# A change to a kernel

A Trainium2 kernel in Tile. Each change is traced through the code before it is run; then its result is given, and at the end why.

## The inputs

From the reference program:

~~~python
D_MODEL = 1024
BATCH = 1
SEQ = 1024
DEPTH = 1
HEAD_DIM = 64
BRANCH_WIDTH = D_MODEL // 2
A_GROUPS = ((128, 1), (512, 4), (2048, 16))
A_HEADS = BRANCH_WIDTH // HEAD_DIM
B_HEADS = BRANCH_WIDTH // HEAD_DIM
B_KV_HEADS = B_HEADS // 4
M_HEADS = 4
M_HEAD_DIM = BRANCH_WIDTH // M_HEADS
N_MEM = 256
GRID_W = 64
ROPE_THETA = 10000.0
Q_BLOCK = 128
NORM_EPS = 1e-6
NEG_INF = -1e30
N_BRANCHES = 3
A_QKV = 3 * len(A_GROUPS) * A_HEADS * HEAD_DIM
B_Q = B_HEADS * HEAD_DIM
B_KV = B_KV_HEADS * HEAD_DIM
M_Q = M_HEADS * M_HEAD_DIM
SPLIT_SIZES = (A_QKV, B_Q, B_KV, B_KV, M_Q, BRANCH_WIDTH, BRANCH_WIDTH, BRANCH_WIDTH, N_BRANCHES * D_MODEL)
IN_WIDTH = A_QKV + B_Q + 2 * B_KV + M_Q + 3 * BRANCH_WIDTH + N_BRANCHES * D_MODEL
kernel_name = 'hybrid_dilated_axial_memory_block'
_drawn_inputs = setup_inputs
def setup_inputs(seed: int = 0) -> dict:
    key = jax.random.key(seed)
    ks = jax.random.split(key, 16)
    nrm = jax.random.normal
    f32 = jnp.float32
    return {
        'x': nrm(ks[0], (BATCH, SEQ, D_MODEL), f32),
        'mem': nrm(ks[1], (BATCH, N_MEM, D_MODEL), f32),
        'g_pre': 1.0 + 0.05 * nrm(ks[2], (DEPTH, D_MODEL), f32),
        'w_in': nrm(ks[3], (DEPTH, D_MODEL, IN_WIDTH), f32) * D_MODEL ** -0.5,
        'b_merge': 0.1 * nrm(ks[4], (DEPTH, N_BRANCHES * D_MODEL), f32),
        'q_norm': 1.0 + 0.05 * nrm(ks[5], (DEPTH, HEAD_DIM), f32),
        'k_norm': 1.0 + 0.05 * nrm(ks[6], (DEPTH, HEAD_DIM), f32),
        'g_mem': 1.0 + 0.05 * nrm(ks[7], (DEPTH, D_MODEL), f32),
        'w_mem_kv': nrm(ks[8], (DEPTH, D_MODEL, 2 * M_Q), f32) * D_MODEL ** -0.5,
        'w_br_a': nrm(ks[9], (DEPTH, BRANCH_WIDTH, D_MODEL), f32) * BRANCH_WIDTH ** -0.5,
        'w_br_b': nrm(ks[10], (DEPTH, BRANCH_WIDTH, D_MODEL), f32) * BRANCH_WIDTH ** -0.5,
        'w_br_m': nrm(ks[11], (DEPTH, BRANCH_WIDTH, D_MODEL), f32) * BRANCH_WIDTH ** -0.5,
        'w_out': nrm(ks[12], (DEPTH, D_MODEL, D_MODEL), f32) * D_MODEL ** -0.5,
        'g_post': 1.0 + 0.05 * nrm(ks[13], (DEPTH, D_MODEL), f32),
    }
def setup_inputs(seed=0):
    import zlib
    import numpy as np
    out = dict(_drawn_inputs(seed))
    spreads = {}
    factors = {'q_norm': 10.486, 'k_norm': 3.782, 'g_mem': 8.0, 'w_br_a': 5.11}
    for name, (base, spread) in spreads.items():
        noise = np.random.default_rng([zlib.crc32(name.encode()), seed]).standard_normal(out[name].shape)
        drawn = base * np.exp(spread * noise) if base else spread * noise
        out[name] = __import__('jax').numpy.asarray(drawn.astype(out[name].dtype))
    for name, factor in factors.items():
        out[name] = (out[name] * factor).astype(out[name].dtype)
    return out
~~~

## The kernel

This version passes the check below. Parts that the changes do not touch are left out, as marked.

~~~python
from contextlib import ExitStack
import numpy as np
import concourse.bass as bass
import concourse.tile as tile
from concourse import mybir
from concourse._compat import with_exitstack
F32 = mybir.dt.float32
R = mybir.dt.float32r
AF = mybir.ActivationFunctionType
OP = mybir.AluOpType
AX = mybir.AxisListType
D = 1024
S = 1024
NT = 8
P = 128
EPS = 1e-6
HD = 64
DIL = (1, 4, 16)
C_ID, C_GP, C_GM, C_BM, C_END = 0, 130, 138, 146, 426
B_COS, B_SIN, B_QN, B_QS, B_KN, B_KS = 0, 512, 170, 234, 298, 362
M_SCALE = 128 ** -0.5
def key_blocks(g):
    if g == 2:
        return [(c, 128) for c in range(0, S, 128)]
    L = S // DIL[g]
    out = []
    for c0 in range(0, S, L):
        out.append((c0, 64))
        out += [(c0 + o, 128) for o in range(64, L - 64, 128)]
        out.append((c0 + L - 64, 64))
    return out
def window(g, T):
    if g == 2:
        return T * 128, T * 128 + 128, 256
    L = S // DIL[g]
    c0 = (T * 128) // L * L
    lo = max(T * 128 - 64, c0)
    hi = min(T * 128 + 192, c0 + L)
    return lo, hi, lo - (T * 128 - 64)
@with_exitstack
def block(ctx: ExitStack, tc: tile.TileContext, x, xT, memT, cst, msk, bcst, tabA, gpost,
          wu, wb, wmem, wbr, wout, out):
    nc = tc.nc
    V, A, G, PE = nc.vector, nc.scalar, nc.gpsimd, nc.tensor
    const = ctx.enter_context(tc.tile_pool(name="const", bufs=1))
    hp = ctx.enter_context(tc.tile_pool(name="hp", bufs=16))
    wp = ctx.enter_context(tc.tile_pool(name="wp", bufs=2))
    ps = ctx.enter_context(tc.tile_pool(name="ps", bufs=1, space=bass.MemoryType.PSUM))
    dram = ctx.enter_context(tc.tile_pool(name="dram", bufs=1, space=bass.MemoryType.DRAM))
    def psd():
        return ps.tile([P, 512], F32, name="d", tag="d", bufs=2)
    bank = {}
    def phase_psum(name, s2=0, s1=0, t=0, o=0):
        assert 2 * s2 + s1 + t + o <= 6
        bank["n"] = (s2, s1, t, o)
        bank["pool"] = tc.tile_pool(name=name, bufs=1, space=bass.MemoryType.PSUM, reuse_waits="tile")
        bank["p"] = bank["pool"].__enter__()
    def end_psum():
        bank["pool"].__exit__(None, None, None)
    def pss():
        return bank["p"].tile([P, 2, 512], F32, name="sc", tag="s2", bufs=bank["n"][0])
    def pss1():
        return bank["p"].tile([P, 512], F32, name="s1", tag="s1", bufs=bank["n"][1])
    def pst():
        return bank["p"].tile([P, 4, 128], F32, name="tr", tag="t", bufs=bank["n"][2])
    def pso():
        return bank["p"].tile([P, 512], F32, name="ov", tag="o", bufs=bank["n"][3])
    phase_psum("ps_m", s1=3, t=2, o=1)
    cs = const.tile([P, C_END], F32, name="cs")
    nc.sync.dma_start(cs, cst)
    ident = cs[:, C_ID:C_ID + 128]
    ones = const.tile([P, 1], F32, name="ones")
    V.memset(ones, 1.0)
    mhalf = const.tile([P, 16], F32, name="mhalf")
    V.memset(mhalf, -0.5)
    rb = const.tile([P, S], F32, name="rb")
    rcol = const.tile([P, NT], F32, name="rcol")
    nrcol = const.tile([P, NT], F32, name="nrcol")
    rsq = const.tile([P, NT], F32, name="rsq")
    hbm = const.tile([P, 24], F32, name="hbm")
    V.tensor_scalar(hbm, cs[:, C_BM:C_BM + 24], 0.5, None, op0=OP.mult)
    def split(dst_h, dst_l, src):
        A.activation(dst_h, src, AF.Copy)
        V.tensor_tensor(dst_l, src, dst_h.bitcast(F32), op=OP.subtract)
    extra = []
    def load_w(src, n=1024):
        if extra:
            extra.append(extra.pop(0))
        raw = (extra[0] if extra else wp).tile([P, 1024], F32, name="wr", bufs=WR)
        nc.sync.dma_start(raw[:, :n], src)
        wh = wp.tile([P, 1024], R, name="wh")
        wl = wp.tile([P, 1024], R, name="wl")
        split(wh[:, :n], wl[:, :n], raw[:, :n])
        k = n // 128
        return (wh[:, :n].rearrange("p (k f) -> p k f", k=k),
                wl[:, :n].rearrange("p (k f) -> p k f", k=k))
    def passes(out_ps, terms):
        n = len(terms)
        for i, (a, b) in enumerate(terms):
            PE.matmul(out_ps, a, b, start=i == 0, stop=i == n - 1)
    def rstd_of(dst, ssq, n, post=None):
        G.tensor_scalar(dst, ssq, 1.0 / n, EPS, op0=OP.mult, op1=OP.add)
        w = dst.shape[-1]
        G.tensor_tensor(dst, dst, mhalf[:, :w], op=OP.pow)
        if post is not None:
            G.tensor_scalar(dst, dst, post, None, op0=OP.mult)
    ctx.enter_context(tc.manual_schedule(engines={mybir.EngineType.PE}))
    hh = [hp.tile([P, S], R, name=f"hh{k}", tag="big") for k in range(8)]
    hl = [hp.tile([P, S], R, name=f"hl{k}", tag="big") for k in range(8)]
    def dense(w, half, dst):
        wh, wl = w
        t = slice(half * 512, half * 512 + 512)
        for k in range(8):
            PE.matmul(dst, wh[:, k, :], hh[k][:, t], start=k == 0, stop=False)
            yield 216
            PE.matmul(dst, wh[:, k, :], hl[k][:, t], start=False, stop=False)
            yield 216
            PE.matmul(dst, wl[:, k, :], hh[k][:, t], start=False, stop=k == 7)
            yield 216
# ... lines 120 to 122 left out
    def prepare(n):
        if n == len(queue) and n in early and n not in ready:
            ready[n] = early[n]()
        if n < len(queue) and n not in ready:
            ready[n] = queue[n][0]()
    done = [0]
    def run_items(count):
        for _ in range(count):
            n = done[0]
            prepare(n)
            prepare(n + 1)
            yield from queue[n][1](ready.pop(n))
            done[0] += 1
    def cost_items(count):
        return sum(q[2] for q in queue[done[0]:done[0] + count])
    def weave(count, att=None, att_cost=0.0, lead=1.0, prio=ATT_PRIO):
# ... lines 139 to 142 left out
        while live_d or live_a:
            if live_d and (not live_a or a / att_cost >= min(1.0, d / dc * lead)):
                try:
                    d += next(dg)
# ... lines 147 to 155 left out
    UNIT = 48 * 216.0
    def add_unit(src, evac):
        def gen(w):
            for half in range(2):
                p = psd()
                yield from dense(w, half, p)
                evac(half, p)
        queue.append((lambda: load_w(src), gen, UNIT))
    fp = {}
    thd = dram.tile([24, P, S], F32, name="thd")
    spilled = set()
    def add_filler(j):
        spilled.add(j)
        def evac(half, p):
            th = fp["p"].tile([P, 512], F32, name="fth", bufs=2)
            V.tensor_tensor(th, p, rb[:, half * 512:half * 512 + 512], op=OP.mult)
            A.activation(th, th, AF.Tanh, scale=0.5, bias=hbm[:, j:j + 1])
            nc.sync.dma_start(thd[j, :, half * 512:half * 512 + 512], th)
        add_unit(wu[U_M + j], evac)
    def add_gate(i, p_):
        def evac(half, p):
            th = fp["p"].tile([P, 512], F32, name="fth", bufs=2)
            V.tensor_tensor(th, p, rb[:, half * 512:half * 512 + 512], op=OP.mult)
            A.activation(p, th, AF.Tanh, scale=0.5)
            V.scalar_tensor_tensor(th, p, 1.0, th, op0=OP.add, op1=OP.mult)
            nc.sync.dma_start(g2d[i, p_, :, half * 512:half * 512 + 512], th)
        add_unit(wu[U_G + 4 * i + p_], evac)
    g2d = dram.tile([3, 4, P, S], F32, name="g2d")
    od = dram.tile([3, 4, P, S], F32, name="od")
    lbd = dram.tile([8, S], F32, name="lbd")
    rld = dram.tile([8, S], F32, name="rld")
    std = dram.tile([4, 2, 3, 2, S], F32, name="std")
    wgd = dram.tile([4, 2, 3, S], F32, name="wgd")
    tsd = dram.tile([4, 4, P, 2, 512], F32, name="tsd")
    def pool(name, side="left"):
        p = tc.tile_pool(name=name, bufs=1, side=side, reuse_waits="tile")
        return p, p.__enter__()
    def close(p):
        p.__exit__(None, None, None)
# ... lines 195 to 198 left out
    KS = kvl.tile([P, 2, S], R, name="KS")
    VS = kvl.tile([P, NT, 2, 64], F32, name="VS")
    kmh = ml.tile([P, 4, 256], R, name="kmh")
    kml = ml.tile([P, 4, 256], R, name="kml")
    vmh = ml.tile([P, 2, 4, 128], R, name="vmh")
    vml = ml.tile([P, 2, 4, 128], R, name="vml")
    xk = [st.tile([P, S], F32, name=f"xk{k}") for k in range(8)]
    acc = st.tile([P, S], F32, name="acc")
    def cols_of(col, acc, n):
        p = pst()
        for T in range(n):
            PE.transpose(p[:, T, :], acc[:, T * 128:T * 128 + 128], ident)
        V.tensor_reduce(col, p[:, :n], axis=AX.X, op=OP.add)
    def rows_of(col, n):
        p = pst()
        for T in range(n):
            PE.transpose(p[:, T, :], col[:, T:T + 1].to_broadcast([P, 128]), ident)
        return p[:, :n].rearrange("p a b -> p (a b)")
    def x_tile(k):
        g = cs[:, C_GP + k:C_GP + k + 1]
        for e in range(2):
            t = slice(e * 512, e * 512 + 512)
            A.activation(hh[k][:, t], xk[k][:, t], AF.Copy, scale=g)
            V.scalar_tensor_tensor(hl[k][:, t], xk[k][:, t], g, hh[k][:, t].bitcast(F32), op0=OP.mult, op1=OP.subtract)
    def x_sq(k):
        if k == 0:
            A.activation(acc, xk[k], AF.Square)
        else:
            A.activation(xk[k], xk[k], AF.Square)
            V.tensor_tensor(acc, acc, xk[k], op=OP.add)
    def fetch_wb(c0):
        raws = []
        for i in range(2):
            raw = wp.tile([P, 1024], F32, name="wr", bufs=WR)
            raws.append(raw.rearrange("p (k f) -> p k f", k=4))
        return raws, mb.tile([P, 8, 256], R, name="wbh"), mb.tile([P, 8, 256], R, name="wbl")
    def load_wb(c0):
        raws, th, tl = fetch_wb(c0)
        for i in range(2):
            nc.sync.dma_start(raws[i], wb[:, 4 * i:4 * i + 4, c0:c0 + 256])
            split(th[:, 4 * i:4 * i + 4], tl[:, 4 * i:4 * i + 4], raws[i])
        return th, tl
    def proj_tok(w, T, dst):
        th, tl = w
        t = slice(T * 128, T * 128 + 128)
        for k in range(8):
            PE.matmul(dst, hh[k][:, t], th[:, k], start=k == 0, stop=False)
            yield 109
            PE.matmul(dst, hl[k][:, t], th[:, k], start=False, stop=False)
            yield 109
            PE.matmul(dst, hh[k][:, t], tl[:, k], start=False, stop=k == 7)
            yield 109
    def qk_norm_rope(p, nh, T, Ct, St, post, dst):
        w = nh * 64
        t1 = mb.tile([P, 256], F32, name="t1b", bufs=2)
        t2 = mb.tile([P, 256], F32, name="t2b", bufs=2)
        A.activation(t2[:, :w], p[:, :w], AF.Square)
        ss = mb.tile([P, 4], F32, name="ssb", bufs=2)
# ... lines 257 to 270 left out
    def k_norm(p, T):
# ... lines 272 to 274 left out
        ss = st.tile([P, 2, 2], F32, name="kss", bufs=4)
# ... lines 276 to 287 left out
    def kv_out(n, kn):
        tp = pst()
        for t in range(2):
            PE.transpose(tp[:, t, :], kn[:, t].rearrange("p a b -> p (a b)"), ident)
        kd = KS[:, :, n * 256:n * 256 + 256]
        for kv in range(2):
            src = tp[kv * 64:kv * 64 + 64, 0:2, :].rearrange("p t q -> p (t q)")
            A.activation(kd[0:64, kv], src, AF.Copy)
            if kv:
                A.activation(kd[64:128, kv], src, AF.Copy)
            V.tensor_tensor(kd[64:128, kv], src, kd[kv * 64:kv * 64 + 64, kv].bitcast(F32), op=OP.subtract)
    def kv_proj():
        banks = [pss1(), pss1(), pss1(), pso()]
        th, tl = wkv
        for k in range(8):
            if k == 7:
                rstd_cols()
            for T in range(NT):
                dst = banks[T // 2][:, T % 2 * 256:T % 2 * 256 + 256]
                t = slice(T * 128, T * 128 + 128)
                for i, (a, b) in enumerate([(hh[k][:, t], th[:, k]), (hl[k][:, t], th[:, k]), (hh[k][:, t], tl[:, k])]):
                    PE.matmul(dst, a, b, start=k == 0 and T % 2 == 0 and i == 0, stop=k == 7 and T % 2 == 1 and i == 2)
        return banks
    def rstd_cols():
        for i in range(2):
            cols_of(rcol[:, 4 * i:4 * i + 4], acc[:, i * 512:i * 512 + 512], 4)
        rstd_of(rcol, rcol, D)
        G.tensor_tensor(rsq, rcol, rcol, op=OP.mult)
        G.tensor_scalar(rsq, rsq, 1.0 / HD, None, op0=OP.mult)
        fp["rstd"] = G.tensor_scalar(nrcol, rcol, -1.0, None, op0=OP.mult)
    mh, mlo, mm, part, kns = [], [], [], [], []
    def mem_prep(c):
        if c == 0:
            mm.extend(st.tile([P, 256], F32, name=f"macc{i}") for i in range(2))
        mh.append(st.tile([P, 4, 256], R, name=f"mh{c}", tag=f"xk{2 + c}"))
        mlo.append(st.tile([P, 4, 256], R, name=f"ml{c}", tag=f"xk{4 + c}"))
# ... lines 324 to 332 left out
    def kn_mult(n):
        t1, ss = part[n]
        kn = st.tile([P, 2, 2, 64], F32, name="kn", bufs=4)
        kns.append(kn)
        V.tensor_tensor(kn, t1, ss[:, :, :, None].to_broadcast([P, 2, 2, 64]), op=OP.mult)
        for t in range(2):
            T = 2 * n + t
            vv = banks[n].rearrange("q (t h d) -> q t h d", t=2, h=4)[:, t, 2:4]
            r = rcol[:, T:T + 1]
            A.activation(VS[:, T], vv, AF.Copy, scale=r)
    def kv_gen(banks):
        def src(n):
            return banks[n].rearrange("q (t h d) -> q t h d", t=2, h=4)[:, :, 0:2], 2 * n
        for i in range(2):
            kt.append(st.tile([P, 4, 2, 2, 64], F32, name=f"kt{i}", tag=f"xk{6 + i}"))
# ... lines 348 to 358 left out
    def b_q(c, w):
        for T in range(NT):
            p = psd() if T % 2 else pss1()
            yield from proj_tok(w, T, p[:, 0:256])
            qk_norm_rope(p, 4, T, tabs["Cq"], tabs["Sq"], -0.125, QN[T][:, 4 * c:4 * c + 4])
    PROJ = 8 * 24 * 109.0
    raws, *wkv = fetch_wb(512)
    def load_wkv(i):
        nc.sync.dma_start(raws[i // 2][:, i % 2 * 2:i % 2 * 2 + 2], wb[:, 2 * i:2 * i + 2, 512:768])
    def split_wkv(i):
        split(wkv[0][:, 2 * i:2 * i + 2], wkv[1][:, 2 * i:2 * i + 2], raws[i // 2][:, i % 2 * 2:i % 2 * 2 + 2])
# ... lines 370 to 375 left out
    bt = st.tile([P, 1024], F32, name="bt")
    nc.sync.dma_start(bt, bcst)
    ET = mybir.EngineType
# ... lines 379 to 381 left out
    for nm in ("Ck", "Sk", "Cq", "Sq"):
        tabs[nm] = (st if nm[1] == "k" else mb).tile([P, NT, 64], F32, name=nm)
    def table(nm, src, gv, E):
        E.tensor_tensor(tabs[nm], bt[:, src:src + 512].rearrange("p (t d) -> p t d", t=NT),
                        cs[:, gv:gv + 64][:, None, :].to_broadcast([P, NT, 64]), op=OP.mult)
# ... lines 387 to 401 left out
    for c in range(2):
        t = st.tile([P, 4, 256], F32, name=f"mt{c}", tag=f"xk{c}")
# ... lines 404 to 414 left out
    def mem_norm_a():
        mm.append(st.tile([P, 2], F32, name="col"))
        cols_of(mm[2], mm[0], 2)
        with tc.high_priority(offset=200):
            rstd_of(mm[2], mm[2], D)
    def mem_norm_b():
        mm.append(st.tile([P, 256], F32, name="mbc"))
        V.tensor_copy(mm[3], rows_of(mm[2], 2))
    def kv_prep(u):
        raw = wp.tile([P, 1024], F32, name="wr", bufs=WR)
        nc.sync.dma_start(raw, wmem[u])
        wh = wp.tile([P, 1024], R, name="wh")
        wl = wp.tile([P, 1024], R, name="wl")
        A.activation(wh, raw, AF.Copy)
        V.tensor_tensor(wl, raw, wh.bitcast(F32), op=OP.subtract)
        return wh.rearrange("p (k f) -> p k f", k=8), wl.rearrange("p (k f) -> p k f", k=8)
    def kv_evac(u, p):
        t = st.tile([P, 256], F32, name="kvt", bufs=2)
        V.scalar_tensor_tensor(t, p[:, 0:256], -M_SCALE if u < 4 else 1.0, mm[3], op0=OP.mult, op1=OP.mult)
        if u < 4:
            split(kmh[:, u], kml[:, u], t)
        else:
            def tail():
                tp = pst()
                for j in range(2):
                    PE.transpose(tp[:, j, :], t[:, j * 128:j * 128 + 128], ident)
                split(vmh[:, :, u - 4, :], vml[:, :, u - 4, :], tp[:, 0:2, :])
            late.append(tail)
    def add_kv(u):
        def gen(w):
            wh, wl = w
            p = psd()
            for k in range(8):
                if u == 0 and k == MN_A:
                    mem_norm_a()
                if u == 0 and k == MN_B:
                    mem_norm_b()
                for i, (a, b) in enumerate([(wh[:, k, :], mh[k // 4][:, k % 4]), (wh[:, k, :], mlo[k // 4][:, k % 4]), (wl[:, k, :], mh[k // 4][:, k % 4])]):
                    PE.matmul(p[:, 0:256], a, b, start=k == 0 and i == 0, stop=k == 7 and i == 2)
                    yield 109
                if u and k == KV_K and late:
                    late.pop()()
            kv_evac(u, p)
        queue.append((lambda: kv_prep(u), gen, 24 * 109.0))
    MQ = {}
    def mq_unit(h):
        def evac(half, p):
            if half == 0:
                MQ[h] = (mt_.tile([P, S], R, name="mqh", bufs=1), mt_.tile([P, S], R, name="mql", bufs=1))
            qh, ql = MQ[h]
            t = slice(half * 512, half * 512 + 512)
            split(qh[:, t], ql[:, t], p)
            if late:
                late.pop()()
        add_unit(wu[U_MQ + h], evac)
    for u in range(8):
        add_kv(u)
    mq_unit(0)
    weave(8)
    close(startp)
    qp, ql_ = pool("qn")
    QN = [ql_.tile([P, 8, 64], F32, name=f"qn{T}") for T in range(NT)]
    mtp, mt_ = pool("mt")
    fp["p"] = mt_
    def m_att(h):
        qh, ql = MQ[h]
        for _ in range(4):
            yield 250
        st = {}
        def scores(n):
            sv = pss1().rearrange("p (t k) -> p t k", t=2)
            nm = mt_.tile([P, 2], F32, name="mnm", bufs=3)
            l = mt_.tile([P, 2], F32, name="mls", bufs=3)
            pm = mt_.tile([P, 2, 256], F32, name="pm", bufs=2)
            for j in range(2):
                t = slice((2 * n + j) * 128, (2 * n + j) * 128 + 128)
                passes(sv[:, j], [(qh[:, t], kmh[:, h]), (qh[:, t], kml[:, h]), (ql[:, t], kmh[:, h])])
            V.tensor_reduce(nm, sv, axis=AX.X, op=OP.min)
            V.tensor_tensor(nm, nm, rcol[:, 2 * n:2 * n + 2], op=OP.mult)
            for j in range(2):
                A.activation(pm[:, j], sv[:, j], AF.Exp, scale=nrcol[:, 2 * n + j:2 * n + j + 1], bias=nm[:, j:j + 1],
                             accum_out=l[:, j:j + 1])
            rl = mt_.tile([P, 2], F32, name="mrl", bufs=4)
            V.reciprocal(rl, l)
            for j in range(2):
                V.tensor_scalar(pm[:, j], pm[:, j], rl[:, j:j + 1], None, op0=OP.mult)
            st[n] = pm
        def trans(n):
            pm = st[n]
            tp = pst().rearrange("p (k t) q -> p k t q", k=2)
            for kt in range(2):
                for j in range(2):
                    PE.transpose(tp[:, kt, j, :], pm[:, j, kt * 128:kt * 128 + 128], ident)
            ph = mt_.tile([P, 2, 256], R, name="mph", bufs=2)
            pl = mt_.tile([P, 2, 256], R, name="mpl", bufs=2)
            split(ph, pl, tp.rearrange("p k t q -> p k (t q)"))
            st[n] = (ph, pl)
        def pv(n):
            ph, pl = st.pop(n)
            o = pso()
            terms = []
            for kt in range(2):
                terms += [(vmh[:, kt, h], ph[:, kt]), (vmh[:, kt, h], pl[:, kt]), (vml[:, kt, h], ph[:, kt])]
            passes(o[:, 0:256], terms)
            om = mt_.tile([P, 256], F32, name="om", bufs=2)
            A.activation(om, o[:, 0:256], AF.Copy)
            nc.sync.dma_start(od[2, h, :, n * 256:n * 256 + 256], om)
        for n in range(7):
            if n < 4:
                scores(n)
            yield 654
            if 0 <= n - 2 < 4:
                trans(n - 2)
            yield 436
            if 0 <= n - 3 < 4:
                pv(n - 3)
            yield 654
    M_COST = 1000.0 + 7 * (654 * 2 + 436.0)
    queue.append((lambda: load_wb(0), lambda w: b_q(0, w), PROJ))
    mq_unit(1)
    queue.append((lambda: load_wb(256), lambda w: b_q(1, w), PROJ))
    mq_unit(2)
    mq_unit(3)
    add_gate(2, 2)
    early[len(queue)] = lambda: load_w(wu[U_G + 11])
    weave(1)
    weave(2, m_att(0), M_COST, 1.2)
    weave(2, m_att(1), M_COST, 1.2)
    weave(1, m_att(2), M_COST, 1.0)
    weave(1, m_att(3), M_COST, 1.0)
    close(mtp)
    close(mbp)
    close(mlp)
    end_psum()
    phase_psum("ps_b", s1=2, t=3, o=1)
    with tc.tile_pool(name="ba", bufs=1, reuse_waits="tile") as ba:
        fp["p"] = ba
        QQ = {}
        def q_prep(T):
            if T:
                QQ[T] = (ba.tile([P, 8, 128], R, name="QH", bufs=2), ba.tile([P, 8, 128], R, name="QL", bufs=2))
            QH, QL = [v.rearrange("p (j e) q -> p e j q", e=2) for v in QQ[T]]
            tp = pst()
            for j in range(4):
                PE.transpose(tp[:, j, :], QN[T][:, 2 * j:2 * j + 2].rearrange("p a b -> p (a b)"), ident)
            for e in range(2):
                a, b = slice(e * 64, e * 64 + 64), slice(64 - e * 64, 128 - e * 64)
                A.activation(QH[a, e], tp[a], AF.Copy)
                A.activation(QH[b, e], tp[a], AF.Copy)
            for e in range(2):
                a = slice(e * 64, e * 64 + 64)
                V.tensor_tensor(QL[0:64, e], tp[a], QH[a, e].bitcast(F32), op=OP.subtract)
        KB = ba.tile([P, 2, S], R, name="KB")
        QQ[0] = (ba.tile([P, 8, 128], R, name="QH", bufs=2), ba.tile([P, 8, 128], R, name="QL", bufs=2))
        lh = ba.tile([P, 512], R, name="blh")
        ll = ba.tile([P, 512], R, name="bll")
        lsum = [ba.tile([P, 512], F32, name=f"bl{i}") for i in range(2)]
        one = ba.tile([P, 1], R, name="one")
        nmt = [ba.tile([P, 68], F32, name=f"bnm{i}") for i in range(2)]
        def b_const():
            G.tensor_scalar(KB[64:68], ones[64:68, :, None].to_broadcast([4, 2, S]), -1.0, None, op0=OP.mult)
            G.tensor_copy(KB[0:64], KS[0:64].bitcast(F32))
            G.tensor_copy(one, ones)
            for t in nmt:
                V.memset(t, 0.0)
        half = [slice(0, 512), slice(512, 1024)]
        def token_block(k):
            tb = [ba.tile([P, 512], F32, name=f"tb{j}", bufs=1) for j in range(4)]
            def whole(dst, i, e):
                return lambda: V.tensor_tensor(dst, hh[i][:, half[e]].bitcast(F32), hl[i][:, half[e]].bitcast(F32), op=OP.add)
            def sub(dst, x, y):
                return lambda: V.tensor_tensor(dst, x, y, op=OP.subtract)
            def store(j, src):
                def fn():
                    h = ba.tile([P, 512], R, name="tbh", bufs=2)
                    l = ba.tile([P, 512], R, name="tbl", bufs=2)
                    split(h, l, src)
                    for x, part in enumerate((h, l)):
                        nc.sync.dma_start(tsd[j, k, :, x], part.bitcast(F32))
                return fn
            b11, b12, b22, b21 = tb
            return [whole(b12, k, 1), whole(b11, k, 0), sub(b11, b12, b11), store(0, b11),
                    whole(b22, k + 4, 1), sub(b12, b22, b12), store(2, b12),
                    sub(b22, b22, b11), store(1, b22), whole(b21, k + 4, 0), sub(b21, b21, b22), store(3, b21)]
        def b_att():
            st = {}
            blocks = []
            def row_max(i, x):
                T, kv = divmod(i, 2)
                j, c = divmod(x, 2)
                if x == 0:
                    st[i] = dict(n=ba.tile([P, 4, 2], F32, name="bn2", bufs=2))
                QH, _ = QQ[T]
                s = pst().rearrange("p a b -> p (a b)")
                PE.matmul(s, QH[:, kv * 4 + j], KS[:, kv, c * 512:c * 512 + 512], start=True, stop=True)
                fp["last"] = V.tensor_reduce(st[i]["n"][:, j, c:c + 1], s, axis=AX.X, op=OP.min)
                if x == 7:
                    V.tensor_tensor(nmt[i % 2][:, 64:68], st[i]["n"][:, :, 0], st[i]["n"][:, :, 1], op=OP.min)
            def shift(i):
                T, kv = divmod(i, 2)
                tp = pst()
                PE.transpose(tp[0:68, 0, :], nmt[i % 2], ident)
                V.tensor_tensor(QQ[T][1][64:68, 4 * kv:4 * kv + 4], tp[64:68, 0:1, :].to_broadcast([4, 4, 128]),
                                ident[64:68, 64:68, None].to_broadcast([4, 4, 128]), op=OP.mult)
            def scores(i, kt):
                T, kv = divmod(i, 2)
                d = st[i]
                QH, QL = QQ[T]
                s = pss1()
                t, h = slice(kt * 128, kt * 128 + 128), slice(4 * kv, 4 * kv + 4)
                PE.matmul(s, KS[:, kv, t], QH[:, h], start=True, stop=False)
                PE.matmul(s, KB[0:68, kv, t], QL[0:68, h], start=False, stop=True)
                pp = ba.tile([P, 512], F32, name="bp", bufs=BP)
                A.activation(pp, s, AF.Exp, scale=-1.0)
                if kt == 1:
                    G.tensor_tensor(lsum[i % 2], d[0], pp, op=OP.add)
                elif kt > 1:
                    G.tensor_tensor(lsum[i % 2], lsum[i % 2], pp, op=OP.add)
                d[kt] = pp
            def pv(i):
                T, kv = divmod(i, 2)
                d = st[i]
                o = pso()
                for kt in range(NT):
                    e = kt % 2
                    PE.matmul(o[e * 64:e * 64 + 64], VS[:, kt, kv], d.pop(kt), start=kt < 2, stop=kt >= NT - 2)
                d["ob"] = ba.tile([64, 512], F32, name="obt", bufs=2)
                A.activation(d["ob"], o[64:128], AF.Copy)
                V.tensor_tensor(d["ob"], d["ob"], o[0:64], op=OP.add)
                split(lh, ll, lsum[i % 2])
            def final(i):
                T, kv = divmod(i, 2)
                d = st.pop(i)
                lt = pst().rearrange("p a b -> p (a b)")[0:1]
                passes(lt, [(one, x) for x in (lh, ll)])
                lr = ba.tile([1, 512], F32, name="blr", bufs=2)
                A.activation(lr, lt, AF.Copy)
                nc.sync.dma_start(lbd[4 * kv:4 * kv + 4, T * 128:T * 128 + 128], lr.rearrange("p (j q) -> p j q", j=4))
                ob = d["ob"]
                for j in range(4):
                    h = kv * 4 + j
                    nc.sync.dma_start(od[1, h // 2, (h % 2) * 64:(h % 2) * 64 + 64, T * 128:T * 128 + 128],
                                      ob[:, j * 128:j * 128 + 128])
            b_const()
            q_prep(0)
            yield 436
            for _ in range(6):
                yield 300
            for n in range(128 + LAG_F + 8):
                if n < 128:
                    i, x = divmod(n, 8)
                    row_max(i, x)
                    if n in (16, 40, 64, 88):
                        blocks += token_block((n - 16) // 24)
                    if blocks and 2 <= x <= 6:
                        with tc.issue_after(fp["last"].ins):
                            blocks.pop(0)()
                    yield 216
                    if i % 2 and i < 15 and x == 4:
                        q_prep((i + 1) // 2)
                        yield 436
                else:
                    yield END_PAD
                if n % 8 == LAG_S % 8 and 0 <= n - LAG_S < 128:
                    shift((n - LAG_S) // 8)
                    yield 109
                m = n - LAG_T
                if m < 0:
                    yield START_PAD
                elif m < 128:
                    scores(*divmod(m, 8))
                    yield 432
                m = n - LAG_P
                if 0 <= m < 128 and m % 8 == 7:
                    pv(m // 8)
                    yield 8 * 432
                m = n - LAG_F
                if m >= 0 and m % 8 == 7 and m < 128:
                    final(m // 8)
                    yield 432
        B_COST = 128 * 1080.0 + 16 * (218 + 432 + 109) + 1800 + LAG_T * START_PAD + (LAG_F + 8) * END_PAD
        ng = 0
        for i in (2, 1, 0):
            for p_ in range(4):
                if (i, p_) not in ((2, 0), (2, 1), (2, 2)) + GATES_A:
                    add_gate(i, p_)
                    ng += 1
        for j in FILL_B:
            add_filler(j)
            ng += 1
        early[len(queue)] = lambda: load_w(wu[2])
        weave(ng, b_att(), B_COST, B_LEAD, B_PRIO)
        rl = ba.tile([P, 64], F32, name="rl")
        nc.sync.dma_start(rl, lbd.rearrange("h (a b) -> (h a) b", b=64))
        V.reciprocal(rl, rl)
        nc.sync.dma_start(rld.rearrange("h (a b) -> (h a) b", b=64), rl)
    close(qp)
    close(kvp)
    end_psum()
    phase_psum("ps_a", s1=4, t=2)
    pss1()
    cbp, cb = pool("cb", "right")
    abp, ab = pool("ab")
    with tc.tile_pool(name="aa", bufs=1, reuse_waits="tile") as aa:
        fp["p"] = aa
        mask = aa.tile([P, 384], F32, name="mask")
        nc.sync.dma_start(mask, msk)
        tab = aa.tile([P, 2, S], F32, name="tab")
        nc.sync.dma_start(tab, tabA)
        vd = aa.tile([P, 2, 4, 2, 64], F32, name="vda")
        G.memset(vd, 0.0)
        V.tensor_tensor(tab[:, 0], tab[:, 0], rb, op=OP.mult)
        G.tensor_tensor(tab[:, 1], tab[:, 1], rb, op=OP.mult)
        def half_of(ap, half, g):
            if g == 0:
                return ap[:, half * 512:half * 512 + 512]
            n = S // DIL[g] // 2
            return ap.rearrange("p (r u) -> p r u", r=DIL[g])[:, :, half * n:half * n + n]
        def classes(ap, g):
            return ap if g == 0 else ap.rearrange("p (u r) -> p r u", r=DIL[g])
        OPS = {}
        def rope_half(o, half, p, scale, g):
            t = slice(half * 512, half * 512 + 512)
            t1 = ab.tile([P, 512], F32, name="t1a", bufs=3)
            t2 = ab.tile([P, 512], F32, name="t2a", bufs=3)
            cos, sin = tab[:, 0, t], tab[:, 1, t]
            def mult(out, x, y):
                if scale is None:
                    return V.tensor_tensor(out, x, y, op=OP.mult)
                return V.scalar_tensor_tensor(out, x, scale, y, op0=OP.mult, op1=OP.mult)
            for a in range(4):
                i, j = slice(32 * a, 32 * a + 32), slice(32 * (a ^ 1), 32 * (a ^ 1) + 32)
                mult(t2[i], p[j], sin[j])
            fp["last"] = mult(t1, p, cos)
            G.tensor_tensor(half_of(o, half, g), classes(t1, g), classes(t2, g), op=OP.add)
        def add_a(p_, g):
            base = (p_ * 3 + g) * 3
            d = OPS[p_, g] = {}
            def qk_evac(name, scale):
                def evac(half, p):
                    if half == 0:
                        d[name] = ab.tile([P, S], F32, name=f"a{name}", bufs=2)
                    rope_half(d[name], half, p, scale, g)
                return evac
            def v_evac(half, p):
                if half == 0:
                    d["vt"] = aa.tile([P, S], F32, name="vta", bufs=1)
                vt = d["vt"]
                n = S // DIL[g]
                rv = rb[:, half * 512:half * 512 + 512]
                if g == 0:
                    dst = vt[:, half * 512:half * 512 + 512]
                else:
                    r = DIL[g]
                    dst = vt.rearrange("p (r u) -> p r u", r=r)[:, :, half * (n // 2):(half + 1) * (n // 2)]
                    p, rv = [v.rearrange("p (u r) -> p r u", r=r) for v in (p, rv)]
                fp["last"] = V.tensor_tensor(dst, p, rv, op=OP.mult)
                if half == 1 and g < 2:
                    for h in range(2):
                        hs = slice(h * 64, h * 64 + 64)
                        for e in range(2):
                            src = vt[hs].rearrange("p (r u) -> p r u", r=DIL[g])[:, :, e * (n - 64):e * (n - 64) + 64]
                            G.tensor_copy(vd[hs, e, :DIL[g], h], src)
            units = [(base, qk_evac("q", -0.125)), (base + 1, qk_evac("k", None)), (base + 2, v_evac)]
            for u, evac in units if base else units[::-1]:
                add_unit(wu[u], evac)
        def item(p_, g):
            blocks = key_blocks(g)
            d, st, raws = {}, {}, {}
            full = [i for i, b in enumerate(blocks) if b[1] == 128]
            part = [i for i, b in enumerate(blocks) if b[1] == 64]
            order = full + part
            pos = {b: i for i, b in enumerate(order)}
            def values(i0):
                if i0 == 0:
                    d["vs"] = aa.tile([P, 12, 2, 64], F32, name="avs", bufs=1)
                vs, vt = d["vs"], d["ops"]["vt"]
                grp = order[i0:i0 + 4]
                tp = pst()
                for j, b in enumerate(grp):
                    c, m = blocks[b]
                    if m == 128:
                        src = vt[:, c:c + m]
                    else:
                        src = vd[:, int(c % (S // DIL[g]) > 0), c // (S // DIL[g])].rearrange("p z u -> p (z u)")
                    PE.transpose(tp[:, j, :], src, ident)
                n = len(grp)
                A.activation(vs[:, i0:i0 + n].rearrange("p b h d -> p b (h d)"), tp[:, :n], AF.Copy)
            def blocks_of(T):
                lo, hi, _ = window(g, T)
                return [(i, c - lo, m) for i, (c, m) in enumerate(blocks) if lo <= c < hi]
            def scores(b):
                if b == 0:
                    d["ops"] = OPS.pop((p_, g))
                    d["lx"] = aa.tile([P, 2, NT], F32, name="lxa", bufs=2)
                    d["sts"] = cb.tile([P, 2, 2, NT], F32, name="sts", bufs=2)
                qa, ka = d["ops"]["q"], d["ops"]["k"]
                for j in range(4):
                    T = 4 * b + j
                    lo, hi, _ = window(g, T)
                    n = hi - lo
                    if j % 2 == 0:
                        banks = [pss1(), pss1()]
                    raws[T] = [x[:, j % 2 * 256:j % 2 * 256 + n] for x in banks]
                    for h in range(2):
                        hs = slice(h * 64, h * 64 + 64)
                        PE.matmul(raws[T][h], qa[hs, T * 128:T * 128 + 128], ka[hs, lo:hi], start=True, stop=True)
            def soft(T):
                lo, hi, mo = window(g, T)
                n = hi - lo
                sts, lx, sv = d["sts"], d["lx"], raws.pop(T)
                pr = aa.tile([P, 576], F32, name="pra", bufs=5)
                for h in range(2):
                    src = pr[:, h * n:h * n + n]
                    bias = sts[:, h, 0, T:T + 1]
                    moved = n == 192 and (h == 0) == (blocks_of(T)[0][2] == 64)
                    raw = pr[:, 384:576] if moved else src
                    fp["last"] = V.tensor_tensor_reduce(raw, sv[h], mask[:, mo:mo + n], 1.0, 3.0e38, OP.add, OP.min, bias)
                    if moved:
                        a, c = (64, 0) if h == 0 else (0, 128)
                        A.activation(src[:, h * 64:h * 64 + 128], raw[:, a:a + 128], AF.Exp, scale=-1.0, bias=bias,
                                     accum_out=sts[:, h, 1, T:T + 1])
                        A.activation(src[:, 128 - h * 128:192 - h * 128], raw[:, c:c + 64], AF.Exp, scale=-1.0,
                                     bias=bias, accum_out=lx[:, h, T:T + 1])
                    else:
                        A.activation(src, raw, AF.Exp, scale=-1.0, bias=bias, accum_out=sts[:, h, 1, T:T + 1])
                st[T] = pr
            def trans(T):
                lo, hi, mo = window(g, T)
                n = hi - lo
                pr = st[T]
                kb = blocks_of(T)
                tp = pst()
                pp = aa.tile([P, 4, 128], F32, name="app", bufs=6)
                terms = [[], []]
                def add(slot, h, i):
                    terms[h].append((pos[i], h, pp[:, slot]))
                if n == 192:
                    f, e = [[b[0] for b in kb if b[2] == m][0] for m in (128, 64)]
                    for slot, c in enumerate((0, 256, 128)):
                        PE.transpose(tp[:, slot, :], pr[:, c:c + 128], ident)
                    for h in range(2):
                        add(h, h, f)
                        add(2, h, e)
                    k = 3
                else:
                    k = 0
                    for i, c, m in kb:
                        for h in range(2):
                            PE.transpose(tp[:, k, :], pr[:, h * n + c:h * n + c + 128], ident)
                            add(k, h, i)
                            k += 1
                A.activation(pp[:, :k], tp[:, :k], AF.Copy)
                st[T] = terms
            def pv(b):
                if b == 0:
                    d["og"] = OG[p_, g] = cb.tile([P, S], F32, name="og", bufs=4)
# ... lines 872 to 888 left out
            def stats():
# ... lines 890 to 898 left out
                sr = cb.tile([32, 128], F32, name="sr", bufs=1)
# ... lines 900 to 927 left out
        def joined(*pieces):
            pieces = [x for x in pieces if x]
            return (lambda: [fn() for fn, _ in pieces]), sum(c for _, c in pieces)
        def plan(it, pre, nxt):
            out = []
            def combining(T):
                if todo and T == STEP_T[-len(todo)]:
                    with tc.issue_after(fp["last"].ins):
                        todo.pop(0)()
            def ready():
                if pre and pre["key"][1] == 2:
                    todo.extend(combine(pre["key"][0], [OG.pop((pre["key"][0], x)) for x in range(3)]))
            if it and not pre:
                out.append(it["scores"][0])
            for T in range(NT if it else 4):
                if T == 2 and pre:
                    out += [(lambda: None, 300.0), pre["stats"]]
                if it and 4 <= T < 4 + len(it["values"]):
                    out += [(lambda: None, 300.0), it["values"][T - 4]]
                if it:
# ... lines 948 to 954 left out
                if T == 3:
                    out.append(joined(pre and pre["pv"][1], it and it["scores"][1]))
                    if pre and it:
                        out.append((ready, 0.0))
                if T == 7:
                    out.append(joined(it["pv"][0], nxt and nxt["scores"][0]))
            return out
        def run(pieces):
            for fn, cost in pieces:
                yield cost
                fn()
        OG = {}
        def combine(p_, ogs):
            c = {}
            wgt = [None] * 3
            def load(g):
                wgt[g] = (ab if p_ < 3 else cb).tile([P, S], F32, name="wgt", bufs=3 if p_ < 3 else 1)
                for h in range(2):
                    nc.sync.dma_start(wgt[g][h * 64:h * 64 + 64], wgd[p_, h, g:g + 1].to_broadcast([64, S]))
            def fetch():
                c["t"] = cb.tile([P, 3, 2, 16], F32, name="cpt", bufs=1)
                for h in range(2):
                    nc.sync.dma_start(c["t"][h * 64:h * 64 + 64], std[p_, h].rearrange("g s (i e) -> i g s e", e=16))
            def weights():
                cpt = c["t"]
                mn = cb.tile([P, 16], F32, name="cmn", bufs=2)
                V.tensor_tensor(mn, cpt[:, 0, 0], cpt[:, 1, 0], op=OP.min)
                V.tensor_tensor(mn, mn, cpt[:, 2, 0], op=OP.min)
                eg = cb.tile([P, 3, 16], F32, name="ceg", bufs=1)
                V.tensor_tensor(eg, cpt[:, :, 0], mn[:, None, :].to_broadcast([P, 3, 16]), op=OP.subtract)
                A.activation(eg, eg, AF.Exp, scale=-1.0)
                dn = cb.tile([P, 3, 16], F32, name="cdn", bufs=1)
                V.tensor_tensor(dn, eg, cpt[:, :, 1], op=OP.mult)
                ds_ = cb.tile([P, 16], F32, name="cds", bufs=2)
# ... lines 989 to 996 left out
            def weigh(g):
                wv = wgt[g].rearrange("p (b a) -> p a b", b=16)
                ogv = ogs[g].rearrange("p (a b) -> p a b", b=16)
                V.tensor_tensor(ogv, ogv, wv, op=OP.mult)
                if g < 2 and p_ == 3:
                    load(g + 1)
                if g:
                    G.tensor_tensor(ogs[0], ogs[0], ogs[g], op=OP.add)
                if g == 2:
                    nc.sync.dma_start(od[0, p_], ogs[0])
# ... lines 1007 to 1009 left out
        BL = {n: {} for n in range(len(pairs))}
        def load_pair(n, u):
            BL[n][u] = wp.tile([P, 1024], F32, name="wr", bufs=WR)
            nc.sync.dma_start(BL[n][u], wu[U_M + pairs[n][u]])
        def own_blocks(n):
            wh = wp.tile([P, 1024], R, name="wh")
            wl = wp.tile([P, 1024], R, name="wl")
            split(wh, wl, BL[n][0])
            for j in range(2):
                BL[n][("A11", "A12")[j]] = wh[:, half[j]], wl[:, half[j]]
        half = [slice(0, 512), slice(512, 1024)]
        def first_blocks():
            load_pair(0, 0)
            load_pair(0, 1)
            own_blocks(0)
        TB, WHOLE = {}, {}
        def token_tiles(nm, tiles):
            for t in tiles:
                k = len(TB.setdefault(nm, []))
                WHOLE[nm, k] = t
                TB[nm].append([t[:, half[x]] for x in range(2)])
        def load_block(nm, ks=None):
            for k in ks or range(len(TB[nm])):
                src = tsd[int(nm[1]) - 1, k]
                if (nm, k) in WHOLE:
                    nc.sync.dma_start(WHOLE[nm, k].bitcast(F32), src.rearrange("p x t -> p (x t)"))
                else:
                    for x in range(2):
                        nc.sync.dma_start(TB[nm][k][x].bitcast(F32), src[:, x])
        todo = []
        STEP_T = (4, 6, 0, 2, 5)
# ... lines 1041 to 1045 left out
        for n in range(len(seq)):
# ... lines 1047 to 1053 left out
            if last:
                token_tiles("T2", [ab.tile([P, S], R, name="wgt", bufs=3) for k in range(3)])
                spare = [ab.tile([P, 512], R, name=f"t{j}a", bufs=3) for j in (1, 2) for k in range(3)]
                TB["T2"].append(spare[0:2])
                TB["T3"] = [spare[2:4], spare[4:6]]
                token_tiles("T3", [ab.tile([P, S], R, name=f"a{c}", bufs=2) for c in "qk"])
# ... lines 1060 to 1072 left out
    SF = [sr.tile([P, 512], F32, name=f"sf{j}") for j in range(4)]
    token_tiles("T1", [ab.tile([P, S], R, name=f"a{c}", bufs=2) for c in "qk"])
    token_tiles("T1", [t1l.tile([P, S], R, name=f"T1{k}") for k in (2, 3)])
# ... lines 1076 to 1079 left out
    PRODUCTS = (("A11", "B11"), ("A12", "B21"), ("S2", "T2"), ("S3", "T3"), ("S4", "B22"), ("S1", "T1"), ("A22", "T4"))
    last = len(pairs) - 1
    def part(n, j):
        return BL[n][j // 2][:, half[j % 2]]
    def weight_sum(n, j):
        u, v, op = {1: (part(n, 2), part(n, 3), OP.add), 2: (SF[0], part(n, 0), OP.subtract),
                    3: (part(n, 0), part(n, 2), OP.subtract), 4: (part(n, 1), SF[1], OP.subtract)}[j]
        G.tensor_tensor(SF[j - 1], u, v, op=op)
    def block_of(n, nm):
        src = part(n, 3) if nm == "A22" else SF[int(nm[1]) - 1]
        t = sr.tile([P, 2, 512], R, name="ch", bufs=5)
        split(t[:, 0], t[:, 1], src)
        BL[n][nm] = t[:, 0], t[:, 1]
    def nth(n, i):
        return PRODUCTS[{4: 6, 5: 4, 6: 5}.get(i, i) if n == last else i]
    def prod(n, i):
        an, bn = nth(n, i)
        dst = pss1()
        ah, al = [v.rearrange("p (k f) -> p k f", k=4) for v in BL[n][an]]
        passes(dst, [t for k in range(4) for t in (
            (ah[:, k], TB[bn][k][0]), (ah[:, k], TB[bn][k][1]), (al[:, k], TB[bn][k][0]))])
        return dst
    p1, v, y, w = [sr.tile([P, 512], F32, name=f"sp{j}") for j in range(4)]
    def add(dst, x, z):
        V.tensor_tensor(dst, x, z, op=OP.add)
    def gate_out(n, u, t, x, z):
        r = sr.tile([P, 512], F32, name="rs", bufs=2)
        j = pairs[n][u]
        add(r, x, z)
        V.tensor_tensor(r, r, rb[:, half[t]], op=OP.mult)
        return lambda: (A.activation(r, r, AF.Tanh, scale=0.5, bias=hbm[:, j:j + 1]),
                        nc.scalar.dma_start(thd[j, :, half[t]], r))
# ... lines 1112 to 1128 left out
    GG = {}
    def g_load(i, k):
        ot = pre["p"].tile([P, S], F32, name="ot", bufs=4)
        nc.sync.dma_start(ot, od[i, k])
        gt = pre["p"].tile([P, S], F32, name="gt", bufs=2)
        nc.sync.dma_start(gt, g2d[i, k])
        GG[i, k] = [ot, gt]
    def r_load(k):
        rt = my.tile([P, S], F32, name="raw", bufs=2)
        for h in range(2):
            nc.sync.dma_start(rt[h * 64:h * 64 + 64], rld[2 * k + h:2 * k + h + 1].to_broadcast([64, S]))
        GG[1, k].append(rt)
    def g_mult(i, k):
        ot, gt = GG[i, k][:2]
        V.scalar_tensor_tensor(ot, ot, 0.5, gt, op0=OP.mult, op1=OP.mult)
        if i == 1:
            V.tensor_tensor(ot, ot, GG[i, k][2], op=OP.mult)
    def g_split(i, k, t):
        b = k + 4 * (i == 1)
        split(hh[b][:, t], hl[b][:, t], GG[i, k][0][:, t])
    YW = {}
    steps = [(n, i, f) for n, i in enumerate((2, 1, 0)) for f in range(8)]
    def y_load(m):
        if m < len(steps):
            _, i, f = steps[m]
            YW[m] = wp.tile([P, 1024], F32, name="wr", bufs=WR)
            nc.sync.dma_start(YW[m][:, 0:512], wbr[i, f])
    def y_split(m):
        if m < len(steps):
            t = wp.tile([P, 1024], R, name="wh")
            split(t[:, 0:512], t[:, 512:1024], YW[m][:, 0:512])
            YW[m] = [t[:, 512 * x:512 * x + 512].rearrange("p (k f) -> p k f", k=4) for x in range(2)]
    pre = {}
    com = combine(3, [OG.pop((3, x)) for x in range(3)])
    COM = {(0, 0): 0, (1, 1): 1, (2, 1): 2, (3, 1): 3, (4, 1): 4}
    def slot(n, i):
        first = n == 0
        if not first and i == 1 and n < last:
            load_pair(n + 1, 1)
        if i == 6 and n + 1 < last:
            load_pair(n + 2, 0)
        todo_ = (("S2",), ("S3", "A22"), ("S4",), ("S1",)) if first else (("A22",), ("S4",), ("S1",))
# ... lines 1171 to 1213 left out
    before = None
# ... lines 1215 to 1232 left out
    wo += [(mg.tile([P, D], R, name=f"woh{k}"), mg.tile([P, D], R, name=f"wol{k}")) for k in range(4, 8)]
    raws, THS = {}, {}
    def th_load(m):
        if m < len(steps):
            _, i, f = steps[m]
            THS[m] = my.tile([P, S], F32, name="th", bufs=3)
            nc.sync.dma_start(THS[m], thd[8 * i + f])
    def wo_load(k):
        raws[k] = my.tile([P, D], F32, name="raw", bufs=2)
        nc.sync.dma_start(raws[k], wout[k])
    def y_unit(m):
        n, i, f = steps[m]
        wh, wl = YW.pop(m)
        s = pss()
        for h in half:
            terms = []
            for k in range(4):
                gh, gl = [x[k + 4 * (i == 1)][:, h] for x in (hh, hl)]
                terms += [(wh[:, k], gh), (wh[:, k], gl), (wl[:, k], gh)]
            passes(s[:, int(h.start > 0)], terms)
        return s
    def y_evac(m, s):
        n, i, f = steps[m]
        sv = s.rearrange("p a b -> p (a b)")
        th = THS.pop(m)
        if n == 0:
            accs[f] = mg.tile([P, S], F32, name=f"acc{f}")
            V.scalar_tensor_tensor(accs[f], th, 1.0, sv, op0=OP.add, op1=OP.mult)
        else:
            V.scalar_tensor_tensor(th, th, 1.0, sv, op0=OP.add, op1=OP.mult)
            G.tensor_tensor(accs[f], accs[f], th, op=OP.add)
# ... lines 1264 to 1266 left out
    for m, (n, i, f) in enumerate(steps):
# ... lines 1268 to 1281 left out
        if n < 2:
            if f - 1 in (0, 1, 3, 5):
                g_mult(j, f // 2)
            if f - 2 in (0, 1, 3, 5):
                g_split(j, (f - 1) // 2, slice(0, S))
        if m >= 15 and m < 23:
            wo_load(m - 15)
        if n == 2:
# ... lines 1290 to 1294 left out
    gp = fo.tile([P, D], F32, name="gp")
    nc.sync.dma_start(gp, gpost)
    prep = pre["pp"]
    for T in range(NT):
        t = slice(T * 128, T * 128 + 128)
        ah = wp.tile([P, 8, 128], R, name="wh")
        al = wp.tile([P, 8, 128], R, name="wl")
# ... lines 1302 to 1320 left out
        xt = fo.tile([P, D], F32, name="xt", bufs=1)
        nc.sync.dma_start(xt, x[t, :])
        res = fo.tile([P, D], F32, name="res", bufs=2)
        ss = fo.tile([P, 4], F32, name="fss", bufs=2)
# ... lines 1325 to 1330 left out
        else:
            sq = fo.tile([P, 512], F32, name="fsq", bufs=1)
# ... lines 1333 to 1348 left out
START_PAD, END_PAD = 700, 300
MN_A, MN_B = 0, 7
KV_K = 5
WR, KV_STEP, RB_WAIT, KN_PAD = 2, 700, 1500, 2800.0
LAG_S, LAG_T, LAG_P, LAG_F = 10, 12, 14, 15
BP = 12
B_LEAD, B_PRIO = 1.0, 120
G_AT = 4
ATT_PRIO = 120
LA_T, LA_P = 2, 3
FILL_B = (16, 17)
GATES_A = ((0, 1), (0, 2), (0, 3))
U_G = 36
U_MQ = 48
U_M = 52
# ... lines 1364 to 1372 left out
    def unit(cols):
        return w[:, cols].reshape(8, P, 128).transpose(1, 0, 2)
# ... lines 1375 to 1408 left out
    def angles(pos, dr):
        half = dr // 2
        inv = np.power(f(10000.0), -np.arange(half, dtype=f) * f(2.0) / f(dr))
        a = pos.astype(f)[:, None] * inv[None, :]
        return np.cos(a), np.sin(a)
# ... lines 1414 to 1435 left out
_ORDER = ['x', 'xT', 'memT', 'cst', 'msk', 'bcst', 'tabA', 'gpost', 'wu', 'wb', 'wmem', 'wbr', 'wout']
def kernel(**inputs):
# ... lines 1438 to 1443 left out
    for n in _ORDER:
        a = np.ascontiguousarray(arr[n])
        arrays[f"in_{n}"] = a
        args.append(nc.dram_tensor(f"in_{n}", a.shape, mybir.dt.from_np(a.dtype), kind="ExternalInput").ap())
    args.append(nc.dram_tensor("out_0", (S, D), F32, kind="ExternalOutput").ap())
# ... lines 1449 to 1453 left out
~~~

## The check

Each version is built for the chip and then run in the instruction-level simulator with its race detector on. The run must end, and the outputs must be finite and agree with the reference within bounds. A version can fail by a data race, a semaphore race, a deadlock, NaN or inf, wrong values, a read of memory that it has not written, or a refusal by the build. The simulator fills memory that was never written with NaN and refuses most reads of bytes that still belong to an earlier tile. Tile gives a tile its slot at its first write; tiles of one tag take their slots in the order in which the code first writes them, while other ready work may be reordered; a deadlock over slots is found when the kernel is built.

## Change 1, to the kernel above

~~~diff
--- before.py
+++ after.py
@@ -664,9 +664,9 @@
                 if n < 128:
                     i, x = divmod(n, 8)
                     row_max(i, x)
-                    if n in (16, 40, 64, 88):
-                        blocks += token_block((n - 16) // 24)
-                    if blocks and 2 <= x <= 6:
+                    if n in (8, 36, 64, 92):
+                        blocks += token_block((n - 8) // 28)
+                    if blocks and x in (0, 1, 3):
                         with tc.issue_after(fp["last"].ins):
                             blocks.pop(0)()
                     yield 216
~~~

### Trace

1. The diff, in its order.
   - `if n in (8, 36, 64, 92)` with `token_block((n - 8) // 28)`: alters when the four lists of closures join `blocks`. It touches tags `tb0` to `tb3` (bufs=1), `tbh` and `tbl` (bufs=2), and DRAM tile `tsd`.
   - `if blocks and x in (0, 1, 3)`: alters which trips pop one closure. Five per eight trips become three.

2. Block indices. (8-8)//28=0, (36-8)//28=1, (64-8)//28=2, (92-8)//28=3. All four k are still made, and `hh[k+4]` reaches 7 at most, so no index leaves its range.

3. Is `fp["last"]` valid at the new pop positions? `row_max(i, x)` runs just before on every n < 128 and sets `fp["last"]` to that trip's V `tensor_reduce`. At x=0 it is this trip's own reduce, so `tc.issue_after` has an instruction on the right engine. That closes.

4. How long is one list? `token_block` returns, by index: 0 whole b12, 1 whole b11, 2 sub, 3 store(0), 4 whole b22, 5 sub, 6 store(2), 7 sub, 8 store(1), 9 `whole(b21, k + 4, 0)`, 10 `sub(b21, b21, b22)`, 11 `store(3, b21)`. That is 12, so four lists make 48 closures.

5. Do the pops cover 48? The old code had 24 trips per list, hence 15 pops against 12, and the last list from n=88 had five periods, 25 pops. New trips by hand:
   - n=8 (x=0): 12 appended and the first is popped on the same trip. Pops at 8, 9, 11, 16, 17, 19, 24, 25, 27, 32, 33, 35 are 12. `blocks` is empty at n=36.
   - n=36 (x=4): 12 appended, no pop. Periods i=5, 6, 7 pop 9. Left: 3.
   - n=64 (x=0): 3+12=15. Periods i=8 to 11, through n=91, pop 12. Left: 3.
   - n=92 (x=4): 3+12=15. Periods i=12 to 15 pop at 96, 97, 99, 104, 105, 107, 112, 113, 115, 120, 121, 123, which is 12. Left: 3.
   
   Total 45 of 48.

6. Is the remainder drained elsewhere? `blocks` is local to `b_att`. The pop stands inside `if n < 128:`; for n of 128 and above the branch is `yield END_PAD`. The remaining body of the loop does `shift`, `scores`, `pv` and `final`, none of which touches `blocks`. The whole of `b_att` is printed, so three closures are never called: indices 9, 10 and 11 of `token_block(3)`.

7. What do they write? Index 11 is `store(3, b21)` with k=3, whose DMAs are `nc.sync.dma_start(tsd[j, k, :, x], part.bitcast(F32))` for x=0, 1. So `tsd[3, 3]`, shape [128, 2, 512], is never written. No other printed line writes `tsd`.

8. Who reads it? `load_block` takes `src = tsd[int(nm[1]) - 1, k]`; for "T4" this is `tsd[3, k]`. `PRODUCTS` holds `("A22", "T4")`, and `prod` runs k in range(4), using `TB[bn][k][0]` and `TB[bn][k][1]`, so k=3 of T4 is needed for every pair. The call that loads T4 lies in left-out lines, but the only printed source of T4 data is `tsd[3]`. The read therefore meets DRAM bytes nobody wrote, on every schedule.

9. Does the overlap of lists break the `tb` slots? At n=64 new `tb3` is made while old b21 awaits its write. A slot is taken at first write, and `blocks.pop(0)` keeps FIFO order, so old b21 is written, subtracted and stored before new tiles are first written. Old b22, read by `sub(b21, b21, b22)`, is also consumed before the new `whole(b22, ...)`. No cycle of slots appears. The last `tb3` tile is never written and so takes no slot.

10. Do earlier pops collide with `hh` or `hl`? The closures only read them, and `g_split`, which rewrites them, comes after this phase. At n=8 the dense inputs exist already, since `b_q` used them earlier. Nothing here.

11. Weighing. One fault is certain and independent of scheduling: the last three closures are dropped and `tsd[3, 3]` stays unwritten. The read of it in the T4 load comes before any NaN in the products of `prod` or in the output, so the forecast is a read of never-written memory, with NaN as its consequence if the load itself were let through.

Verdict before the run: it reads memory that it has not written, or goes out of bounds (chance of passing: 3 in 100).

### Result

The version produced NaN or inf.

~~~text
NonfiniteError: tsd_109 has 65536 nan elements, 100%
~~~

## Trying a fix

Steps 5 to 8 found this fault. The 65536 elements are 128 × 512, one x half of a `tsd[j, k]`; the message gives no indices, but `tsd[3, 3]` fits. Fifteen periods of three pops give 45, so `x in (0, 1, 3)` needs a fourth position to reach 48.

~~~diff
--- before.py
+++ after.py
@@ -667,5 +667,5 @@
                     if n in (8, 36, 64, 92):
                         blocks += token_block((n - 8) // 28)
-                    if blocks and x in (0, 1, 3):
+                    if blocks and x in (0, 1, 3, 5):
                         with tc.issue_after(fp["last"].ins):
                             blocks.pop(0)()
~~~

Each list now empties before the next joins: the last pops fall at n=29, 59, 85 and 115, 48 in all, so `store(3, b21)` runs for every k. The start trips and the gap of 28 stay. No tile is added, so space totals stand. The FIFO order of closures is unchanged, and x=5 was a pop position before the change. The remaining risk is a different interleaving with `q_prep` and the tiles of `tbh` and `tbl`, which is small. Chance of passing: 95 in 100.

The patched version passed the check.

The pass confirms that the 48 closures run and that no slot deadlock or second fault shows; the patched version was not run on a chip. The patch cures the fault, but gives up part of the change: four pops per eight trips, not three. "needs a fourth position" is too strong: the `else:` branch, beside `yield END_PAD`, could drain the remaining three instead, a mend that was not tried.

## Why change 1 failed

The rule that decides the case comes from the code: a closure emits its instructions only when it is popped and called, so the pops up to the last trip must cover every closure added. The NaN fill is the check's. Before the change, five pops per eight trips left spare trips behind every list, the last one included.

A chip would be harmed too (not run): T4's k=3 block would be whatever bytes lie in DRAM, and the A22 product would use them.

The trace in hindsight. Steps 5 to 7 decided it, and they hold: every pop trip and remainder recounts as written. The check reported the loss as NaN in `tsd_109`; step 11 named an unwritten read, with NaN as the consequence, so the verdict had the right bytes but not the kind of failure that the check reported.

Step 8 rested partly on left-out lines, the call that loads T4, and said so. The failing run fits its account that the block is read. The failing run also bears on step 9: a deadlock over slots is found when the kernel is built, and that version, with its overlapping lists, was built and ran until the NaN was found, so the overlap makes no cycle of slots. In the patched version each list empties before the next joins, so its pass says nothing about the overlap. The pass shows no second fault behind the first.

To carry over. When a change alters how often deferred closures are popped or where their lists are added, count pops against closures up to the last trip and see whether anything drains the remainder; a dropped store leaves its DRAM block unwritten.
